# One forward pass through hybrid attention, feed-forward, state-space and latent-attention blocks

A Trainium2 kernel in Tile, and a series of changes to it. Each change is traced through the code, then its result is given.

The kernel carries 512 tokens of width 1024 through a chain of blocks, keeping activations as pairs of F32R tiles: a rounded high half and a low half that holds what the rounding left. Most products are three matmuls in `mm3`, high by high, high by low and low by high, summed in a PSUM bank. Weights arrive by `nc.sync` DMA in `wload` and are split there into `wh` and `wl`, with five slots each. In `block2a` eight groups of state-space heads run through `proj` (group 0 comes from `self.pre` instead), `gate`, `prep` and `core`, each `tr` places a transposed output chunk in `yT`, and `split_out` makes the operand pairs that `gemm_q` multiplies by `ssm_out`. Semaphores come from tracked tile accesses, and a tile takes a slot of its tag only after the tile before it in that slot has had its last access.

## The inputs

The reference program's inputs, by name, type and shape:

~~~text
x: float32 [1, 512, 1024]
mem: float32 [1, 256, 1024]
ln_emb_g: float32 [1024]
ln_emb_b: float32 [1024]
w_in: float32 [1, 1024, 1992]
b_in: float32 [1, 1992]
swa_sinks: float32 [1, 8]
dsa_kv_norm_g: float32 [1, 128]
dsa_w_uk: float32 [1, 8, 128, 64]
dsa_w_uv: float32 [1, 8, 128, 64]
idx_k_ln_g: float32 [1, 64]
idx_k_ln_b: float32 [1, 64]
rel_bias: float32 [32, 16]
w_o: float32 [1, 1024, 1024]
b_o: float32 [1, 1024]
ln1_g: float32 [1, 1024]
ln1_b: float32 [1, 1024]
xa_wq: float32 [1, 1024, 1024]
xa_bq: float32 [1, 1024]
xa_wkv: float32 [1, 1024, 2048]
xa_bkv: float32 [1, 2048]
xa_wo: float32 [1, 1024, 1024]
xa_bo: float32 [1, 1024]
ln2_g: float32 [1, 1024]
ln2_b: float32 [1, 1024]
w_up: float32 [1, 1024, 4096]
b_up: float32 [1, 4096]
w_down: float32 [1, 4096, 1024]
b_down: float32 [1, 1024]
ln3_g: float32 [1, 1024]
ln3_b: float32 [1, 1024]
norm_w_2: float32 [2, 1024]
final_norm_w_2: float32 [1024]
ssm_in_w_2: float32 [1, 1024, 6176]
ssm_conv_w_2: float32 [1, 4, 4096]
ssm_conv_b_2: float32 [1, 4096]
ssm_dt_bias_2: float32 [1, 32]
ssm_A_log_2: float32 [1, 32]
ssm_D_2: float32 [1, 32]
ssm_norm_w_2: float32 [1, 2048]
ssm_out_w_2: float32 [1, 2048, 1024]
mla_in_w_2: float32 [1, 1024, 2752]
mla_q_norm_w_2: float32 [1, 384]
mla_kv_norm_w_2: float32 [1, 256]
mla_uq_w_2: float32 [1, 384, 3072]
mla_ukv_w_2: float32 [1, 256, 4096]
mla_out_w_2: float32 [1, 2048, 1024]
fox_in_w_2: float32 [0, 1024, 8208]
fox_f_bias_2: float32 [0, 16]
fox_out_w_2: float32 [0, 2048, 1024]
dil_in_w_2: float32 [0, 1024, 10240]
dil_out_w_2: float32 [0, 1024, 1024]
~~~

## The kernel

This version passes the check below. Parts that the changes do not touch are left out, as marked.

~~~python
import math
from contextlib import ExitStack
import concourse.bass as bass
import concourse.tile as tile
from concourse import mybir
F32 = mybir.dt.float32
F32R = mybir.dt.float32r
AF = mybir.ActivationFunctionType
ALU = mybir.AluOpType
AX = mybir.AxisListType
P = 128
T = 512
D = 1024
NT = T // P
NEG = -1e30
ALPHA = 2.0 ** 0.25
def f32(ap):
    return ap.bitcast(F32)
class Net:
    def __init__(self, ctx, tc, a):
        self.ctx, self.tc, self.nc, self.a = ctx, tc, tc.nc, a
        self.wp = ctx.enter_context(tc.tile_pool(name="wp", bufs=1))
        self.cp = ctx.enter_context(tc.tile_pool(name="cp", bufs=1))
# ... lines 24 to 30 left out
    def nm(self, s):
        self.n += 1
        return f"{s}_{self.n}"
    def defer(self, f):
        self.late.append(f)
    def flush(self, keep=0, n=99):
        while len(self.late) > keep and n > 0:
            self.late.pop(0)()
            n -= 1
    def banks(self, **tags):
        self.psx.close()
        self.ps = self.psx.enter_context(self.tc.tile_pool(name=self.nm("ps"), bufs=1, space=bass.MemoryType.PSUM, reuse_waits="tile"))
        self.tags = tags
    def bank(self, tag):
        return self.ps.tile([P, 512], F32, tag=tag, name=self.nm(tag), bufs=self.tags[tag])
    def acc(self):
        return self.bank("acc")
    def mm(self):
        return self.bank("mm")
    def pool(self, name, side=None):
        return self.tc.tile_pool(name=name, bufs=1, side=side, reuse_waits="tile")
    def load(self, pool, name, shape, key=None, ap=None, bufs=1, tag=None, eng=None):
        t = pool.tile(shape, F32, tag=tag or name, name=self.nm(name), bufs=bufs)
        (eng or self.nc.scalar).dma_start(t, self.a[key or name] if ap is None else ap)
        return t
    def bcast(self, pool, key, n, bufs=1, tag=None, eng=None):
        return self.load(pool, key, [P, n], ap=self.a[key].to_broadcast([P, n]) if False else self.a[key].partition_broadcast(P), bufs=bufs, tag=tag, eng=eng)
    def consts(self):
        nc = self.nc
        self.ident = self.load(self.cp, "ident", [P, P])
        self.identr = self.cp.tile([P, P], F32R, tag="identr", name="identr")
        nc.vector.tensor_copy(self.identr, self.ident)
        self.mhalf = self.cp.tile([P, 16], F32, tag="mhalf", name="mhalf")
        nc.vector.memset(self.mhalf, -0.5)
        self.eps = {}
        for e in (1e-5, 1e-6):
            self.eps[e] = self.cp.tile([P, 1], F32, tag=f"eps{e}", name=self.nm("eps"))
            nc.vector.memset(self.eps[e], 4 * e)
    def rsq(self, v, n):
        self.nc.gpsimd.tensor_tensor(v, v, self.mhalf[:, :n], op=ALU.pow)
    def nrstd(self, pool, v, n, eps):
        nc = self.nc
        y = pool.tile([P, 2], F32, tag="nr", name=self.nm("nr"), bufs=4)
# ... lines 74 to 78 left out
        nc.vector.scalar_tensor_tensor(v, y1, -3.0, y0, op0=ALU.add, op1=ALU.mult)
    def nbcast(self, pool, key, n, eng=None):
        t = self.bcast(pool, key, n, eng=eng)
        self.nc.gpsimd.tensor_scalar(t, t, -1.0, 1.0, op0=ALU.mult, op1=ALU.mult)
        return t
    def wload(self, ap, n=1024, shape=None, leng=None):
        nc = self.nc
        raw = self.wp.tile([P, 1024], F32, tag="wraw", name=self.nm("wraw"), bufs=3)
        h = self.wp.tile([P, 1024], F32R, tag="wh", name=self.nm("wh"), bufs=5)
        l = self.wp.tile([P, 1024], F32R, tag="wl", name=self.nm("wl"), bufs=5)
        nc.sync.dma_start(raw[:, :n], ap)
        nc.scalar.activation(h[:, :n], raw[:, :n], AF.Copy)
        for o in range(0, n, 512):
            e = slice(o, min(n, o + 512))
            (leng or nc.gpsimd).tensor_tensor(l[:, e], raw[:, e], f32(h[:, e]), op=ALU.subtract)
        return h, l
    def mm3(self, out, aH, aL, bH, bL, first, last):
        mm = self.nc.tensor.matmul
        mm(out, aH, bH, start=first, stop=False, skip_group_check=True)
        mm(out, aH, bL, start=False, stop=False, skip_group_check=True)
        mm(out, aL, bH, start=False, stop=last, skip_group_check=True)
    def split(self, H, L, src, scale=None, bias=None, leng=None):
        nc = self.nc
        if bias is not None and scale is not None:
            raise ValueError
        if bias is not None:
            nc.scalar.activation(H, src, AF.Identity, bias=bias)
            nc.vector.scalar_tensor_tensor(L, src, bias, f32(H), op0=ALU.add, op1=ALU.subtract)
        elif scale is not None:
            nc.scalar.activation(H, src, AF.Copy, scale=scale)
            nc.vector.scalar_tensor_tensor(L, src, scale, f32(H), op0=ALU.mult, op1=ALU.subtract)
        else:
            nc.scalar.activation(H, src, AF.Copy)
            (leng or nc.vector).tensor_tensor(L, src, f32(H), op=ALU.subtract)
    def gemm_s(self, aps, X, evac, ntok=T, pre=(), tags=("mm",), load=None):
        XH, XL = X
        for i, ps in enumerate(pre):
            evac(i, ps[:, :ntok])
        for i in range(len(pre), len(aps)):
            wh, wl = (load or self.wload)(aps[i])
            ps = self.bank(tags[i % len(tags)])
            for k in range(8):
                c = slice(k * P, (k + 1) * P)
                self.mm3(ps[:, :ntok], wh[:, c], wl[:, c], XH[:, k, :ntok], XL[:, k, :ntok], k == 0, k == 7)
            evac(i, ps[:, :ntok])
            self.flush(n=1)
    def gemm_lead(self, aps, X, tags):
        XH, XL = X
        W = [self.wload(ap) for ap in aps]
        pss = [self.bank(tag) for tag in tags]
        for lo in (0, 256):
            q = slice(lo, lo + 256)
            for (wh, wl), ps in zip(W, pss):
                for k in range(8):
                    c = slice(k * P, (k + 1) * P)
                    self.mm3(ps[:, q], wh[:, c], wl[:, c], XH[:, k, q], XL[:, k, q], k == 0, k == 7)
                self.flush(n=1)
            self.flush()
        return pss
    def gemm_m(self, aps, nk, X, evac, nhs=2, nt=NT, tail=4, leng=None):
        XH, XL = X
        nc2 = nk // 2
        for nh in range(nhs):
            accs = [self.acc() for _ in range(nt)]
            last = nh == nhs - 1
            tl = tail if last else 0
            for c in range(nc2 - tl):
                wh, wl = self.wload(aps[nh * nc2 + c], leng=leng)
                for kk in range(2):
                    k = 2 * c + kk
                    n = slice(kk * 512, kk * 512 + 512)
                    for t in range(nt):
                        q = slice(t * P, (t + 1) * P)
                        self.mm3(accs[t], XH[:, k, q], XL[:, k, q], wh[:, n], wl[:, n], k == 0, k == nk - 1)
                        if k == nk - 1:
                            evac(t, nh, accs[t])
            if tl:
                W = [self.wload(aps[nh * nc2 + c], leng=leng) for c in range(nc2 - tl, nc2)]
                for t in range(nt):
                    q = slice(t * P, (t + 1) * P)
                    for ci, (wh, wl) in enumerate(W):
                        for kk in range(2):
                            k = 2 * (nc2 - tl + ci) + kk
                            n = slice(kk * 512, kk * 512 + 512)
                            self.mm3(accs[t], XH[:, k, q], XL[:, k, q], wh[:, n], wl[:, n], k == 0, k == nk - 1)
                    evac(t, nh, accs[t])
                    self.flush(keep=2)
    def gemm_q(self, aps, nk, X, evac, tag="mm", tags=()):
        XH, XL = X
        tags = list(tags)
        bank = lambda: self.bank(tags.pop(0) if tags else tag)
        n4 = nk // 4
        tq = 2 if nk == 8 else 1
        def part(ps, qs, ts, W):
            first = True
            for y, qn in enumerate(qs):
                for k in range(nk):
                    wh, wl = W[y * n4 + k // 4]
                    n = slice((k % 4) * 256, (k % 4) * 256 + 256)
                    for i, t in enumerate(ts):
                        q = slice(t * P, (t + 1) * P)
                        o = (y + i) * 256
                        self.mm3(ps[:, o:o + 256], XH[:, k, q], XL[:, k, q], wh[:, n], wl[:, n], first, k == nk - 1)
                        first = False
        for qn in range(4 - tq):
            W = [self.wload(aps[qn * n4 + c]) for c in range(n4)]
            for ts in ((0, 1), (2, 3)):
                ps = bank()
                part(ps, (qn,), ts, W)
                for i, t in enumerate(ts):
                    evac(t, slice(qn * 256, qn * 256 + 256), ps[:, i * 256:i * 256 + 256], False)
        W = [self.wload(aps[(4 - tq) * n4 + c]) for c in range(tq * n4)]
        for t in range(NT):
            ps = bank()
            part(ps, range(4 - tq, 4), (t,), W)
            evac(t, slice(D - tq * 256, D), ps[:, :tq * 256], True)
            self.flush(keep=2)
    def ln_part(self, pool, t, r, ps, cs):
        if cs.start == 0:
            self.sums[t] = (pool.tile([P, 4], F32, tag="lnsum", name=self.nm("lnsum"), bufs=4), [])
        sm, parts = self.sums[t]
        i = len(parts)
        parts.append(cs)
        self.nc.vector.tensor_tensor_reduce(out=r[:, cs], in0=ps, in1=r[:, cs], scale=1.0, scalar=0.0, op0=ALU.add, op1=ALU.add, accum_out=sm[:, i:i + 1])
    def ln_finish(self, pool, t, r, g, b, eps=1e-5):
        nc = self.nc
        sm, parts = self.sums.pop(t)
        nm = pool.tile([P, 1], F32, tag="lnmu", name=self.nm("lnmu"), bufs=4)
        va = pool.tile([P, 1], F32, tag="lnvar", name=self.nm("lnvar"), bufs=4)
        jk = pool.tile([P, D], F32, tag="jk", name=self.nm("jk"), bufs=1)
# ... lines 209 to 213 left out
        nc.vector.scalar_tensor_tensor(r, r, va, b, op0=ALU.mult, op1=ALU.add)
    def xpose(self, y, XT, t, nk=8, k0=0, tag="mm"):
        nc = self.nc
        q = slice(t * P, (t + 1) * P)
        for kb in range(0, nk, 4):
            m = min(4, nk - kb)
            ps = self.bank(tag)
            for k in range(m):
                nc.tensor.transpose(ps[:, k * P:(k + 1) * P], y[:, (kb + k) * P:(kb + k + 1) * P], self.ident)
            s = ps[:, :m * P].rearrange("p (k c) -> p k c", c=P)
            ks = slice(k0 + kb, k0 + kb + m)
            self.split(XT[0][:, ks, q], XT[1][:, ks, q], s)
    def pair(self, pool, shape, name, bufs=1, tag=None):
        tag = tag or name
        return (pool.tile(shape, F32R, tag=tag + "H", name=self.nm(name + "H"), bufs=bufs),
                pool.tile(shape, F32R, tag=tag + "L", name=self.nm(name + "L"), bufs=bufs))
    def block1(self, dbg):
        nc, a = self.nc, self.a
        ctx = self.sub = ExitStack()
        R = self.R = self.ctx.enter_context(self.pool("R"))
        self.dram = self.ctx.enter_context(self.tc.tile_pool(name="dram", bufs=1, space=bass.MemoryType.DRAM))
        self.hd = [self.dram.tile([P, D], F32, name=f"hd{t}") for t in range(NT)]
# ... lines 236 to 244 left out
        W = [wk(0)]
# ... lines 246 to 257 left out
        for t in range(NT):
            r = res[t]
            st = lnp.tile([P, 2, 6], F32, tag="st", name=self.nm("st"), bufs=2)
            mv = lnp.tile([P, 2], F32, tag="mv", name=self.nm("mv"), bufs=2)
# ... lines 262 to 273 left out
        dp = ctx.enter_context(self.tc.tile_pool(name="dp", bufs=1, space=bass.MemoryType.DRAM))
        usd = dp.tile([8, P, 384], F32, name="usd")
        udd = dp.tile([8, P, 640], F32, name="udd")
# ... lines 277 to 283 left out
        masks = {n: ap.tile([P, (n + 1) * P], F32R, name=f"mk{n}") for n in range(1, NT)}
        snk = self.bcast(ap, "swa_sinks", 8)
        iw = ap.tile([P, NT, 8], F32, name="iw")
# ... lines 287 to 299 left out
        ms = [ap.tile([P, 328], F32, tag="ms", name=self.nm("ms"), bufs=4) for _ in range(NT)]
# ... lines 301 to 310 left out
        cf = ap.tile([P, NT, P], F32, name="cf")
        ikf = ap.tile([P, NT, P], F32, name="ikf")
        ssq = ap.tile([P, NT], F32, name="ssq")
        junk = ap.tile([P, P], F32, name="junk")
        for v in vp:
            nc.gpsimd.memset(f32(v), 0.0)
        st = ap.tile([P, NT, 6], F32, name="ikst")
        mv = ap.tile([P, NT, 2], F32, name="ikmv")
# ... lines 319 to 331 left out
        ikr = ap.tile([P, NT], F32, name="ikr")
# ... lines 333 to 340 left out
        def ev(i, ps):
            H, L = [(x[:, i, :] for x in iq), ka, (x[:, i - 5, :] for x in qa), (x[:, i - 9, :] for x in qb)][0 if i < 4 else 1 if i < 5 else 2 if i < 9 else 3]
            self.split(H, L, ps, bias=bs[:, i:i + 1])
# ... lines 344 to 354 left out
        for n in range(1, NT):
            w = (n + 1) * P
            q = slice(n * P, (n + 1) * P)
            sc = scs[n] = tk.tile([P, w], F32, name=f"sc{n}")
            for h in range(8):
# ... lines 360 to 362 left out
                rl = tk.tile([P, 512], F32, tag="rl", name=self.nm("rl"), bufs=2)
# ... lines 364 to 369 left out
        def rnd():
            for n in range(1, NT):
                m8 = tk.tile([P, 8], F32, tag="m8", name=self.nm("m8"), bufs=4)
# ... lines 373 to 376 left out
        def mask():
            for n in range(1, NT):
                nc.vector.tensor_scalar(masks[n], scs[n], -2e38, NEG, op0=ALU.is_gt, op1=ALU.mult)
# ... lines 380 to 397 left out
        def proj(h):
            half = slice((h % 2) * 64, (h % 2) * 64 + 64)
            uc = slice((h // 2) * P, (h // 2 + 1) * P)
            bt = sp.tile([P, 512], F32, tag="bB", name=self.nm("bB"), bufs=2)
            nc.scalar.dma_start(bt, bass.AP(udd.tensor, udd.offset + h * P * 640 + 127, [[639, P], [1, 512]]))
            ps = self.mm()
            self.mm3(ps, ukH[half, uc], ukL[half, uc], qb[0][half, h // 2, :], qb[1][half, h // 2, :], True, True)
            ql = self.pair(sp, [P, T], "ql", bufs=2)
            self.split(ql[0], ql[1], ps, scale=0.125)
            st[h] = (bt, ql)
        def scores(h, n):
            bt, ql = st[h]
            w = (n + 1) * P
            return self.probs(sp, lambda ps: self.dsa_scores(ql, cT, masks, n, ps, w), w, bt[:, 512 - w:], 1.0)
# ... lines 412 to 435 left out
    def res_tiles(self, ctx, load=False):
        pool = ctx.enter_context(self.pool(self.nm("res")))
        res = [pool.tile([P, D], F32, name=self.nm("res")) for _ in range(NT)]
        if load:
            for t in range(NT):
                self.nc.scalar.dma_start(res[t], self.hd[t])
        return res
    def gemm_ln(self, w, nk, X, ln, nbias, xt, nxt):
        nc = self.nc
        with self.pool(self.nm("lnp")) as lnp:
# ... lines 446 to 460 left out
    def mem_load(self, ctx, rp):
        nc, a = self.nc, self.a
        mp = self.mp = ctx.enter_context(self.pool("mem", "right"))
        self.kd = self.dram.tile([P, 2048], F32, name="kd")
        self.vd = self.dram.tile([P, 2048], F32, name="vd")
        mt = self.mt = self.pair(mp, [P, 8, 256], "mt")
        def memT(i):
            raw = rp.tile([P, 1024], F32, tag="mraw", name=self.nm("mraw"), bufs=2)
# ... lines 469 to 472 left out
    def mem_k(self, W, wk):
        nc, a, mp = self.nc, self.a, self.mp
        def evk(i, ps):
            o = mp.tile([P, 256], F32, tag="ko", name=self.nm("ko"), bufs=3)
            nc.scalar.activation(o, ps, AF.Identity, bias=self.kb[:, i:i + 1])
            nc.sync.dma_start(self.kd[:, i * 256:(i + 1) * 256], o)
        self.gemm_s(range(8), self.mt, evk, ntok=256, tags=("acc",), load=lambda i: W[i] if i < len(W) else wk(i))
    def mem_v(self):
        nc, a, mp = self.nc, self.a, self.mp
        def evv(t, nh, ps):
            o = mp.tile([P, 512], F32, tag="vo", name=self.nm("vo"), bufs=2)
            nc.vector.tensor_tensor(o, ps, self.vb[:, nh * 512:nh * 512 + 512], op=ALU.add)
            nc.sync.dma_start(self.vd[:, t * 1024 + nh * 512:t * 1024 + nh * 512 + 512], o)
        self.gemm_m([a["xa_wv"][i] for i in range(8)], 8, self.mt, evv, nt=2, tail=0)
    def block1b(self, dbg):
# ... lines 488 to 491 left out
        for i, src in enumerate((self.kd, self.vd)):
            for j in range(2):
                raw = xp.tile([P, 1024], F32, tag="kvraw", name=self.nm("kvraw"), bufs=2)
# ... lines 495 to 501 left out
        def evq(i, ps):
            self.split(qT[0][:, i, :], qT[1][:, i, :], ps, bias=bq[:, i:i + 1])
# ... lines 504 to 507 left out
        def scores(h):
            S = xp.tile([P, 4, 256], F32, tag="S", name=self.nm("S"), bufs=2)
            mx = xp.tile([P, 4], F32, tag="mx", name=self.nm("mx"), bufs=3)
            den = xp.tile([P, 4], F32, tag="den", name=self.nm("den"), bufs=3)
# ... lines 512 to 526 left out
        S = scores(0)
        self.gemm_s([a["xa_wq"][i] for i in range(6, 8)], self.xt, lambda i, ps: evq(i + 6, ps))
        ao = self.pair(self.Rb, [P, 8, T], "xb")
        for h in range(4):
            nS = scores(h + 1) if h < 3 else None
            PT = []
# ... lines 533 to 545 left out
            S = nS
# ... lines 547 to 559 left out
        for hf in range(2):
            fT = [self.pair(self.Rb, [P, 8, T], "xb"), self.pair(self.Rc, [P, 4096], "xc")]
            fT[1] = [x.rearrange("p (k t) -> p k t", t=T) for x in fT[1]]
            def evu(i, ps):
                r = fp.tile([P, T], F32, tag="rl", name=self.nm("rl"), bufs=2)
# ... lines 565 to 587 left out
            F = [_Cat([f[x][:, k, :] for f in fT for k in range(8)]) for x in range(2)]
# ... lines 589 to 596 left out
    def rms(self, pool, r, w, ss=None, out=None):
        nc = self.nc
        un = pool.tile([P, D], F32, tag="un", name=self.nm("un"), bufs=2)
        if ss is None:
            ss = pool.tile([P, 1], F32, tag="ss", name=self.nm("ss"), bufs=4)
            nc.scalar.activation(un, r, AF.Square, accum_out=ss)
        self.nrstd(pool, ss, D, 1e-6)
        for i, h in enumerate((slice(0, D),) if out is None else (slice(0, 512), slice(512, D))):
            nc.vector.scalar_tensor_tensor(un[:, h], r[:, h], ss, w[:, h], op0=ALU.mult, op1=ALU.mult)
            if out is not None:
                (nc.sync, nc.scalar)[i].dma_start(out[:, h], un[:, h])
        return un
    def rms_part(self, pool, t, r, ps, cs, last):
        nc = self.nc
        if cs.start == 0:
            self.sums[t] = (pool.tile([P, 4], F32, tag="sq", name=self.nm("sq"), bufs=4), [])
# ... lines 613 to 616 left out
        jk = pool.tile([P, 256], F32, tag="jk", name=self.nm("jk"), bufs=1)
        nc.scalar.activation(jk, r[:, cs], AF.Square, accum_out=sm[:, i:i + 1])
        if last:
            ss = pool.tile([P, 1], F32, tag="ss", name=self.nm("ss"), bufs=4)
            nc.vector.tensor_reduce(out=ss, in_=sm, axis=AX.X, op=ALU.add)
            return ss
    def swa(self, c2, mix, qa, ka, vp, snk, usd, fill):
        nc = self.nc
        sp = c2.enter_context(self.pool("swa"))
        nsnk = sp.tile([P, 8], F32, name="nsnk")
        nc.vector.tensor_scalar_mul(nsnk, snk, -1.0)
        heads = [(pr, kv) for pr in range(4) for kv in range(2)]
        def scores(pr, kv):
            h = pr + 4 * kv
            half = slice(kv * 64, kv * 64 + 64)
            bt = sp.tile([P, 256], F32, tag="bA", name=self.nm("bA"), bufs=2)
            nc.scalar.dma_start(bt, bass.AP(usd.tensor, usd.offset + h * P * 384 + 127, [[383, P], [1, 256]]))
            Ss = []
            for n0 in (0, 2):
                ps = self.bank("sc")
                S = sp.tile([P, 2, 256], F32, tag="S", name=self.nm("S"), bufs=4)
                mx = sp.tile([P, 2], F32, tag="mx", name=self.nm("mx"), bufs=4)
                den = sp.tile([P, 2], F32, tag="den", name=self.nm("den"), bufs=4)
                es = sp.tile([P, 2], F32, tag="es", name=self.nm("es"), bufs=4)
# ... lines 641 to 659 left out
        S = scores(*heads[0])
        for x, (pr, kv) in enumerate(heads):
# ... lines 662 to 664 left out
            PT = self.pair(sp, [P, 896], "PTA", bufs=2)
# ... lines 666 to 682 left out
            S = nS
    def rows_load(self, ap):
        return (self.load(ap, "bk_swa", [32, 384]), self.load(ap, "bk_dsa", [32, 640]), self.load(ap, "ng_swa", [8, 384]),
                self.load(ap, "ng_dsa", [8, 640]), self.load(ap, "rel_bias", [32, 16]))
# ... lines 687 to 704 left out
    def probs(self, sp, scores, w, bias, scale):
# ... lines 706 to 708 left out
        S = sp.tile([P, 512], F32, tag="S", name=self.nm("S"), bufs=6)
        mx = sp.tile([P, 1], F32, tag="mx", name=self.nm("mx"), bufs=8)
        den = sp.tile([P, 1], F32, tag="den", name=self.nm("den"), bufs=8)
# ... lines 712 to 717 left out
    def probs_t(self, S, n, PT):
        w = (n + 1) * P
        pt = self.bank("tr")
        for j in range(n + 1):
            c = slice(j * P, (j + 1) * P)
            self.nc.tensor.transpose(pt[:, c], S[:, c], self.ident)
        d = []
        for x in PT:
            b = x[:, n * P:(n + 1) * P]
            d.append(b if n == 0 else bass.AP(b.tensor, b.offset, [b.ap[0], [384, n + 1], [1, P]]))
        self.split(d[0], d[1], pt[:, :w] if n == 0 else pt[:, :w].rearrange("p (j c) -> p j c", c=P))
    def attn_pipeline(self, sp, nh, proj, scores, out):
        proj(0)
        S = [scores(0, n) for n in range(NT)]
        for h in range(nh):
            PT = self.pair(sp, [P, 1664], "PT", bufs=2)
# ... lines 734 to 736 left out
            for n in range(NT):
                if h + 1 < nh:
                    nS.append(scores(h + 1, n))
                self.probs_t(S[n], n, PT)
            out(h, PT)
            S = nS
    def attn_pv(self, po, V, PT, vs):
        for j in range(NT):
            o = slice(j * 512, j * 384 + 512)
            self.mm3(po[:, j * P:], V[0][:, j, vs], V[1][:, j, vs], PT[0][:, o], PT[1][:, o], j == 0, j == 3)
    def block2a(self, dbg):
        nc, a, u = self.nc, self.a, self.u
        self.rcc.close()
        ctx = self.sub = ExitStack()
        hp = ctx.enter_context(self.pool("ssmc"))
        tri = self.load(hp, "tri", [P, P])
        dt = hp.tile([P, NT, 32], F32, name="dt")
        acum = hp.tile([P, NT, 32], F32, name="acum")
        ea = hp.tile([P, NT, 32], F32, name="ea")
        wde = hp.tile([P, NT, 32], F32, name="wde")
        dec = hp.tile([P, NT, 32], F32, name="dec")
        acd = self.dram.tile([P, P], F32, name="acd")
        cw = self.load(hp, "conv_w", [P, 32, 4])
        cb = self.load(hp, "conv_b", [P, 32])
        nwg = self.load(hp, "ssm_norm_w", [P, 16])
        nc.gpsimd.tensor_scalar(cw, cw, 0.5, 1.0, op0=ALU.mult, op1=ALU.mult)
        nc.gpsimd.tensor_scalar(cb, cb, 0.5, 1.0, op0=ALU.mult, op1=ALU.mult)
        yp = self.pair(self.Rb, [P, 8, T], "xb")
        yT = [f32(x) for x in yp]
        gp = ctx.enter_context(self.pool("ssmg"))
        v4 = lambda v: v.rearrange("p t (h d) -> p t h d", d=64)
        w4 = lambda v: v.rearrange("p (h d) -> p h d", d=64)
        G = [{"xbc": [], "zs": []} for _ in range(9)]
        def conv(g, i, ps):
            m = 4 * g + i
            o = gp.tile([P, T], F32, tag="xbc", name=self.nm("xbc"), bufs=5)
            nc.scalar.activation(o, ps, AF.Identity, bias=cb[:, m:m + 1], scale=cw[:, m, 3:4])
            for j in range(1, 4):
                nc.vector.scalar_tensor_tensor(o[:, j:], ps[:, :T - j], cw[:, m, 3 - j:4 - j], o[:, j:], op0=ALU.mult, op1=ALU.add)
            th = gp.tile([P, T], F32, tag="th", name=self.nm("th"), bufs=1)
            nc.scalar.activation(th, o, AF.Tanh)
            nc.vector.scalar_tensor_tensor(o, th, 1.0, o, op0=ALU.add, op1=ALU.mult)
            G[g]["xbc"].append(o)
        def proj(g, i):
            if g < 8:
                self.gemm_s([a["ssm_xbc"][4 * g + i]], u, lambda _, ps: conv(g, i, ps))
        def gate(g, tp):
            if g == 8:
                return
            if tp == 0:
                G[g]["zw"] = [self.wload(a["ssm_z"][2 * g + c]) for c in range(2)]
            pz = self.mm()
            for k in range(8):
                wh, wl = G[g]["zw"][k // 4]
                n = slice((k % 4) * 256, (k % 4) * 256 + 256)
                for i in range(2):
                    q = slice((2 * tp + i) * P, (2 * tp + i + 1) * P)
                    self.mm3(pz[:, i * 256:i * 256 + 256], u[0][:, k, q], u[1][:, k, q], wh[:, n], wl[:, n], k == 0 and i == 0, k == 7)
            z = gp.tile([P, 2, 256], F32, tag="zs", name=self.nm("zs"), bufs=4)
            pz = pz.rearrange("p (t c) -> p t c", c=256)
            nc.scalar.activation(z, pz, AF.Tanh, scale=0.5)
            nc.vector.scalar_tensor_tensor(z, z, 1.0, pz, op0=ALU.add, op1=ALU.mult)
            G[g]["zs"].append(z)
        def prep(g):
            if g == 8:
                return
            d = G[g]
            xbc = d["xbc"]
            hs = slice(4 * g, 4 * g + 4)
            dsk = self.load(gp, "dsk", [P, 4], ap=a["ssm_D"][hs].partition_broadcast(P), bufs=2)
            BT = self.pair(gp, [P, T], "BT", bufs=1)
            CT = d["CT"] = self.pair(gp, [P, T], "CT", bufs=2)
            self.split(BT[0], BT[1], xbc[0], leng=nc.gpsimd)
            self.split(CT[0], CT[1], xbc[1], leng=nc.gpsimd)
            ps = self.bank("px")
            for c in range(NT):
                q = slice(c * P, (c + 1) * P)
                self.mm3(ps[:, q], BT[0][:, q], BT[1][:, q], CT[0][:, q], CT[1][:, q], c == 0, c == 3)
            cbm = d["cbm"] = gp.tile([P, NT, P], F32, tag="cbm", name=self.nm("cbm"), bufs=2)
            nc.vector.tensor_tensor(cbm, ps.rearrange("p (c t) -> p c t", t=P), tri.unsqueeze(1).to_broadcast([P, NT, P]), op=ALU.mult)
            ps = self.bank("px")
            for c in range(3):
                nc.tensor.transpose(ps[:, c * P:(c + 1) * P], xbc[0][:, c * P:(c + 1) * P], self.ident)
            Bt = d["Bt"] = self.pair(gp, [P, 3 * P], "Bt")
            self.split(Bt[0], Bt[1], ps[:, :3 * P])
            xk = gp.tile([P, NT, 256], F32, tag="xk", name=self.nm("xk"), bufs=1)
            for tp in range(2):
                px = self.bank("px")
                for m in range(4):
                    nc.tensor.transpose(px[:, m * P:(m + 1) * P], xbc[2 + m % 2][:, (2 * tp + m // 2) * P:(2 * tp + m // 2 + 1) * P], self.ident)
                nc.scalar.activation(xk[:, 2 * tp:2 * tp + 2, :], px.rearrange("p (t c) -> p t c", c=256), AF.Copy)
            bc = lambda v, n: v[:, :n, hs].unsqueeze(3).to_broadcast([P, n, 4, 64])
            xd = gp.tile([P, NT, 256], F32, tag="xd", name=self.nm("xd"), bufs=1)
            XX = d["X"] = gp.tile([P, NT, 2, 256], F32R, tag="X", name=self.nm("X"), bufs=1)
            for tp in range(2):
                t2 = slice(2 * tp, 2 * tp + 2)
                nc.vector.tensor_tensor(v4(xd[:, t2, :]), v4(xk[:, t2, :]), dt[:, t2, hs].unsqueeze(3).to_broadcast([P, 2, 4, 64]), op=ALU.mult)
                self.split(XX[:, t2, 0, :], XX[:, t2, 1, :], xd[:, t2, :])
            xw = gp.tile([P, NT, 256], F32, tag="xd", name=self.nm("xw"), bufs=1)
            W = d["W"] = self.pair(gp, [P, 3, 256], "W", bufs=1)
            nc.gpsimd.tensor_tensor(v4(xw[:, 0:3, :]), v4(xk[:, 0:3, :]), bc(wde, 3), op=ALU.mult)
            self.split(W[0], W[1], xw[:, 0:3, :])
            y0 = d["y0"] = gp.tile([P, NT, 256], F32, tag="y0", name=self.nm("y0"), bufs=1)
            nc.gpsimd.tensor_tensor(v4(y0), v4(xk), dsk.unsqueeze(1).unsqueeze(3).to_broadcast([P, NT, 4, 64]), op=ALU.mult)
        def core(g, c):
# ... lines 842 to 846 left out
            Dm = gp.tile([P, 4, P], F32, tag="Dm", name=self.nm("Dm"), bufs=3)
# ... lines 848 to 852 left out
            M = self.pair(gp, [P, 4, P], "M", bufs=2)
            self.split(M[0], M[1], Dm)
            py = self.bank("py")
            if c:
                E = self.pair(gp, [P, 256], "E", bufs=2)
                self.split(E[0], E[1], d["st"])
                po = self.bank("po")[:, :256]
                self.mm3(po, CT[0][:, q], CT[1][:, q], E[0], E[1], True, True)
            for h in range(4):
                dd = slice(h * 64, h * 64 + 64)
                o = py[:, h * P:(h + 1) * P]
                nc.tensor.matmul(o, M[0][:, h, :], XX[:, c, :, dd], start=h == 0, stop=False, skip_group_check=True)
                nc.tensor.matmul(o[:, 0:64], M[1][:, h, :], XX[:, c, 0, dd], start=False, stop=True, skip_group_check=True)
            if c < NT - 1:
                pst = self.bank("px")
                self.mm3(pst[:, :256], Bt[0][:, q], Bt[1][:, q], W[0][:, c, :], W[1][:, c, :], True, True)
                sn = gp.tile([P, 256], F32, tag="st", name=self.nm("st"), bufs=2)
                if c == 0:
                    nc.vector.tensor_copy(sn, pst[:, :256])
                else:
                    nc.gpsimd.tensor_tensor(w4(sn), w4(d["st"]), ch(dec), op=ALU.mult)
                    nc.vector.tensor_tensor(sn, pst[:, :256], sn, op=ALU.add)
                d["st"] = sn
            y = d["y0"][:, c, :]
            py4 = py.rearrange("p (h x d) -> p h x d", x=2, d=64)
            for x in range(2):
                nc.vector.tensor_tensor(w4(y), py4[:, :, x, :], w4(y), op=ALU.add)
            if c:
                yo = gp.tile([P, 256], F32, tag="yo", name=self.nm("yo"), bufs=1)
# ... lines 882 to 884 left out
            ss = gp.tile([P, 1], F32, tag="gss", name=self.nm("gss"), bufs=4)
            sqj = gp.tile([P, 256], F32, tag="yo", name=self.nm("sqj"), bufs=1)
# ... lines 887 to 890 left out
            def tr():
                pt = self.bank("px")
                for i in range(2):
                    nc.tensor.transpose(pt[:, i * P:(i + 1) * P], y[:, i * P:(i + 1) * P], self.ident)
                k = (2 * g) % 8
                dst = yT[g // 4][:, k:k + 2, q]
                src = pt[:, :256].rearrange("p (k c) -> p k c", c=P)
                if g < 4:
                    nc.scalar.activation(dst, src, AF.Copy)
                else:
                    ys = y.rearrange("p (k c) -> p k c", c=P)
                    nc.scalar.activation(ys, src, AF.Copy)
                    nc.sync.dma_start(dst, ys)
            d[f"tr{c}"] = tr
        for i, ps in enumerate(self.pre):
            conv(0, i, ps)
        self.banks(mm=2, px=3, py=2, po=1)
        self.ssm_dt(gp, dt, acum, ea, wde, dec, tri, acd)
        gate(0, 0)
        self.flush(n=1)
        self.flush(n=1)
        prep(0)
        for g in range(8):
            proj(g + 1, 0)
            proj(g + 1, 1)
            core(g, 0)
            core(g, 1)
            G[g]["tr0"]()
            proj(g + 1, 2)
            proj(g + 1, 3)
            gate(g, 1)
            core(g, 2)
            core(g, 3)
            prep(g + 1)
            G[g]["tr1"]()
            gate(g + 1, 0)
            G[g]["tr2"]()
            G[g]["tr3"]()
        self.flush()
        ctx.close()
        self.Rc = self.rcc.enter_context(self.pool("Rc", "right"))
        jp = ctx.enter_context(self.pool("ssmj"))
        yd = self.pair(self.R, [P, 8, T], "xa")
        Y = self.split_out(yp, lambda k: [x[:, k, :] for x in yd], self.Rb, "xbH", scale=nwg)
        res = self.res_tiles(ctx, load=True)
        nw = self.nbcast(jp, "norm_w1", D)
        xt = [x.rearrange("p (k t) -> p k t", t=T) for x in self.pair(self.Rc, [P, 4096], "xc")]
        def evo(t, cs, ps, last):
            ss = self.rms_part(jp, t, res[t], ps, cs, last)
            if last:
                nc.sync.dma_start(self.hd[t], res[t])
                un = self.rms(jp, res[t], nw, ss)
                self.defer(lambda: self.xpose(un, xt, t, tag="px"))
        self.gemm_q([a["ssm_out"][i] for i in range(16)], 16, Y, evo, tags=('mm', 'mm', 'py', 'py'))
        self.pre = self.gemm_lead([a["mla_z"][i] for i in range(4)], xt, ("py", "py", "mm", "mm"))
        self.u = xt
        if self.stop == "ssm":
            for t in range(NT):
                dbg[f"r4_{t}"] = res[t]
    def ssm_dt(self, gp, dt, acum, ea, wde, dec, tri, acd):
        nc, a, u = self.nc, self.a, self.u
        scr = gp.tile([P, NT, 256], F32, tag="y0", name=self.nm("dts"), bufs=1).rearrange("p t c -> p (t c)")
        sl = [scr[:, x * P:(x + 1) * P] for x in range(8)]
        t3 = lambda x: x.rearrange("p (t h) -> p t h", h=32)
        wh, wl = self.wload(a["ssm_dtw"], n=256)
        ps = self.mm()
# ... lines 957 to 959 left out
        raw = gp.tile([P, 4, P], F32, tag="Dm", name=self.nm("dtraw"), bufs=3).rearrange("p h t -> p (h t)")[0:32, :]
        nc.scalar.activation(raw, ps[0:32, :], AF.Copy)
        pt = self.mm()
        for t in range(NT):
            nc.tensor.transpose(pt[:, t * 32:t * 32 + 32], raw[:, t * P:(t + 1) * P], self.ident[0:32, 0:32])
        db, na = sl[7][:, 0:32], sl[7][:, 32:64]
        nc.scalar.dma_start(db, a["ssm_dt_bias"].partition_broadcast(P))
        nc.scalar.dma_start(na, a["ssm_A_log"].partition_broadcast(P))
        bc = lambda v: v.unsqueeze(1).to_broadcast([P, NT, 32])
        nc.scalar.activation(na, na, AF.Exp)
        nc.vector.tensor_scalar_mul(na, na, -1.0)
        v, e, z, z2, q = [t3(x) for x in sl[:5]]
        nc.vector.tensor_tensor(v, pt[:, :P].rearrange("p (t h) -> p t h", h=32), bc(db), op=ALU.add)
        nc.vector.scalar_tensor_tensor(e, v, -1.0, v, op0=ALU.mult, op1=ALU.min)
        nc.scalar.activation(e, e, AF.Exp)
# ... lines 975 to 984 left out
        nc.vector.tensor_tensor(v, dt, bc(na), op=ALU.mult)
        self.defer(lambda: self.ssm_cum(sl, v, dt, acum, ea, wde, dec, tri, acd))
    def ssm_cum(self, sl, v, dt, acum, ea, wde, dec, tri, acd):
        nc, a = self.nc, self.a
# ... lines 989 to 1009 left out
    def block2b(self, dbg):
# ... lines 1011 to 1019 left out
        zd = self.dram.tile([P, 16, T], F32, name="zd")
        with self.pool("mlain") as ip:
            def evz(i, ps):
                z = ip.tile([P, T], F32, tag="z", name=self.nm("z"), bufs=3)
                nc.scalar.activation(z, ps, AF.Silu)
                nc.sync.dma_start(zd[:, i, :], z)
# ... lines 1026 to 1037 left out
            krf = ip.tile([P, NT, P], F32, name="krf")
            for t in range(NT):
                p1, p2 = accs[t], acc2[t // 2][:, (t % 2) * 256:(t % 2) * 256 + 256]
                cn = ip.tile([P, 640], F32, tag="cn", name=self.nm("cn"), bufs=4)
                ss = ip.tile([P, 2], F32, tag="css", name=self.nm("css"), bufs=4)
# ... lines 1043 to 1049 left out
                kx = ip.tile([P, 64], F32, tag="kx", name=self.nm("kx"), bufs=2)
# ... lines 1051 to 1053 left out
                def tr(cn=cn, t=t):
                    self.xpose(cn[:, :384], cq, t, nk=3, tag="acc")
                    self.xpose(cn[:, 384:], ckv, t, nk=2, tag="acc")
# ... lines 1057 to 1070 left out
        VV = self.pair(self.Rb, [P, 8, T], "xb")
# ... lines 1072 to 1075 left out
        def rotq(b):
# ... lines 1077 to 1088 left out
            for tp in range(2):
# ... lines 1090 to 1096 left out
                for i in range(2):
                    t = 2 * tp + i
                    src = pq[:, i * 256:i * 256 + 256].rearrange("p (h d) -> p h d", d=64)
                    ro = hp.tile([P, 4, 2, 64], F32, tag="ro", name=self.nm("ro"), bufs=2)
# ... lines 1101 to 1103 left out
        def proj(h):
            b, hh = h // 4, h % 4
            if h == 0:
                rotq(0)
            if hh == 0:
                st["v"] = self.wload(a["mla_v"][b])
            if hh % 2 == 0:
                st["qw"] = self.wload(a["mla_qn"][h // 2], n=768)
                st["kw"] = self.wload(a["mla_kn"][h // 2], n=512)
                wh, wl = st["v"]
                vb = (h // 2) % 2
                V = [x[:, 2 * vb:2 * vb + 2, :].rearrange("p a (b c) -> p (a b) c", c=256) for x in VV]
                for tp in range(2):
                    pv = self.mm()
                    for k in range(2):
                        n = slice(k * 512 + (hh // 2) * 256, k * 512 + (hh // 2) * 256 + 256)
                        for i in range(2):
                            q = slice((2 * tp + i) * P, (2 * tp + i + 1) * P)
                            self.mm3(pv[:, i * 256:i * 256 + 256], ckv[0][:, k, q], ckv[1][:, k, q], wh[:, n], wl[:, n], k == 0 and i == 0, k == 1)
                    self.split(V[0][:, 2 * tp:2 * tp + 2, :], V[1][:, 2 * tp:2 * tp + 2, :], pv.rearrange("p (t c) -> p t c", c=256))
                st["V"] = V
            qh, ql = st["qw"]
            kh, kl = st["kw"]
            zt = hp.tile([P, T], F32, tag="zt", name=self.nm("zt"), bufs=2)
            nc.scalar.dma_start(zt, zd[:, h, :])
            ps = self.mm()
            for k in range(3):
                c = slice((hh % 2) * 384 + k * P, (hh % 2) * 384 + (k + 1) * P)
                self.mm3(ps, qh[:, c], ql[:, c], cq[0][:, k, :], cq[1][:, k, :], k == 0, k == 2)
            qn = self.pair(hp, [P, T], "qn", bufs=2)
            self.split(qn[0], qn[1], ps)
            ps = self.mm()
            for k in range(2):
                c = slice((hh % 2) * 256 + k * P, (hh % 2) * 256 + (k + 1) * P)
                self.mm3(ps, kh[:, c], kl[:, c], ckv[0][:, k, :], ckv[1][:, k, :], k == 0, k == 1)
            kn = self.pair(hp, [P, T], "kn", bufs=2)
            self.split(kn[0], kn[1], ps)
            self.flush()
            st[h] = (qn, kn, zt, st["V"], st["qr", b][hh])
            if hh == 2 and b < 3:
                rotq(b + 1)
        def scores(h, n):
# ... lines 1146 to 1148 left out
            def mms(ps):
                self.mm3(ps[:, :w], qn[0][:, q], qn[1][:, q], kn[0][:, :w], kn[1][:, :w], True, False)
                nc.tensor.matmul(ps[:, :w], qr[:, q], kr[1][:, :w], start=False, stop=False, skip_group_check=True)
                nc.tensor.matmul(ps[:, :w], qr[64:, q], kr[0][64:, :w], start=False, stop=True, skip_group_check=True)
            return self.probs(hp, mms, w, dmask[:, 512 - w:], sc)
        def out(h, PT):
            _, _, zt, V, _ = st[h]
            po = self.bank("pv")
            self.attn_pv(po, V, PT, slice((h % 2) * P, (h % 2 + 1) * P))
            if h < 8:
                nc.vector.tensor_tensor(oT[0][:, h, :], po, zt, op=ALU.mult)
            else:
                nc.vector.tensor_tensor(zt, po, zt, op=ALU.mult)
                nc.sync.dma_start(oT[1][:, h - 8, :], zt)
        self.attn_pipeline(hp, 16, proj, scores, out)
        ctx.close()
        free = (0, 1, 4, 5, 2, 3, 6, 7)
        O = self.split_out(op, lambda k: [x[:, free[k], :] for x in VV], self.R, "xaH")
        jp = ctx.enter_context(self.pool("mlaj"))
        res = self.res_tiles(ctx, load=True)
        nw = self.nbcast(jp, "final_norm_w", D)
        def evo(t, cs, ps, last):
            ss = self.rms_part(jp, t, res[t], ps, cs, last)
            if last:
                self.rms(jp, res[t], nw, ss, out=self.out[t * P:(t + 1) * P, :])
        self.gemm_q([a["mla_out"][i] for i in range(16)], 16, O, evo)
    def split_out(self, src, dst, pool, tag, scale=None):
        S = [f32(x) for x in src]
        H1 = None
        H, L = [], []
        for k in range(16):
            if k < 8:
                h, l = dst(k)
            else:
                if H1 is None:
                    H1 = pool.tile([P, 8, T], F32R, tag=tag, name=self.nm(tag), bufs=1)
                h, l = H1[:, k - 8, :], src[1][:, k - 8, :]
            self.split(h, l, S[k // 8][:, k % 8, :], scale=None if scale is None else scale[:, k:k + 1])
            H.append(h)
            L.append(l)
        return _Cat(H), _Cat(L)
    def rope(self, pool, out, x, cs, sn, nh):
        nc = self.nc
        t = pool.tile([P, nh, 32], F32, tag=f"rt{nh}", name=self.nm("rt"), bufs=2)
        t2 = pool.tile([P, nh, 32], F32, tag=f"rt{nh}", name=self.nm("rt"), bufs=2)
# ... lines 1194 to 1199 left out
        nc.vector.tensor_tensor(out[:, :, 32:64], out[:, :, 32:64], t2, op=ALU.add)
class _Cat:
    def __init__(self, parts):
        self.parts = parts
    def __getitem__(self, i):
        p, k, q = i
        return self.parts[k][p, q]
def host(inp):
    import numpy as np
    g = lambda k: np.ascontiguousarray(np.asarray(inp[k]))
    c = np.ascontiguousarray
    o = {}
# ... lines 1212 to 1304 left out
def s_tiles(w):
    import numpy as np
    K, M = w.shape
    return np.ascontiguousarray(w.reshape(K // P, P, M // P, P).transpose(2, 1, 0, 3).reshape(M // P, P, K))
def m_tiles(w):
    import numpy as np
    K, N = w.shape
    return np.ascontiguousarray(w.reshape(K // 256, 2, P, N // 512, 512).transpose(3, 0, 2, 1, 4).reshape(N // 512 * (K // 256), P, 1024))
STOPS = {"block1": ("win", "swa", "dsa", "ln1"), "block1b": ("ln2", "ffn"), "block2a": ("ssm",)}
def q_tiles(w):
    import numpy as np
    K, N = w.shape
    return np.ascontiguousarray(w.reshape(K // 512, 4, P, N // 256, 256).transpose(3, 0, 2, 1, 4).reshape(N // 256 * (K // 512), P, 1024))
def build(tc, a, out, dbg=None, stop=None):
    with ExitStack() as ctx:
        n = Net(ctx, tc, a)
# ... lines 1321 to 1329 left out
def kernel(**inputs):
# ... lines 1331 to 1335 left out
    aps = {k[3:]: nc.dram_tensor(k, v.shape, F32, kind="ExternalInput").ap() for k, v in arrays.items()}
    out = nc.dram_tensor("out_0_dram", [T, D], F32, kind="ExternalOutput").ap()
# ... lines 1338 to 1342 left out
~~~

## The check

Each version is built for the chip and then run in the instruction-level simulator with its race detector on. The run must end, and the outputs must be finite and agree with the reference within bounds. A version can fail by a data race (a PSUM bank conflict among them), a semaphore race, a deadlock, NaN or inf, wrong values, a read of memory that it has not written, or a refusal by the build. The simulator fills memory that was never written with NaN and refuses most reads of bytes that still belong to an earlier tile. Tile gives a tile its slot at its first write; tiles of one tag take their slots in the order in which the code first writes them, while other ready work may be reordered; a deadlock over slots is found when the kernel is built.

## Change 1, to the kernel above

~~~diff
--- before.py
+++ after.py
@@ -163,10 +163,8 @@
                             self.mm3(accs[t], XH[:, k, q], XL[:, k, q], wh[:, n], wl[:, n], k == 0, k == nk - 1)
                     evac(t, nh, accs[t])
                     self.flush(keep=2)
-    def gemm_q(self, aps, nk, X, evac, tag="mm", tags=()):
+    def gemm_q(self, aps, nk, X, evac, tag="mm"):
         XH, XL = X
-        tags = list(tags)
-        bank = lambda: self.bank(tags.pop(0) if tags else tag)
         n4 = nk // 4
         tq = 2 if nk == 8 else 1
         def part(ps, qs, ts, W):
@@ -183,13 +181,13 @@
         for qn in range(4 - tq):
             W = [self.wload(aps[qn * n4 + c]) for c in range(n4)]
             for ts in ((0, 1), (2, 3)):
-                ps = bank()
+                ps = self.bank(tag)
                 part(ps, (qn,), ts, W)
                 for i, t in enumerate(ts):
                     evac(t, slice(qn * 256, qn * 256 + 256), ps[:, i * 256:i * 256 + 256], False)
         W = [self.wload(aps[(4 - tq) * n4 + c]) for c in range(tq * n4)]
         for t in range(NT):
-            ps = bank()
+            ps = self.bank(tag)
             part(ps, range(4 - tq, 4), (t,), W)
             evac(t, slice(D - tq * 256, D), ps[:, :tq * 256], True)
             self.flush(keep=2)
@@ -758,7 +756,6 @@
         acd = self.dram.tile([P, P], F32, name="acd")
         cw = self.load(hp, "conv_w", [P, 32, 4])
         cb = self.load(hp, "conv_b", [P, 32])
-        nwg = self.load(hp, "ssm_norm_w", [P, 16])
         nc.gpsimd.tensor_scalar(cw, cw, 0.5, 1.0, op0=ALU.mult, op1=ALU.mult)
         nc.gpsimd.tensor_scalar(cb, cb, 0.5, 1.0, op0=ALU.mult, op1=ALU.mult)
         yp = self.pair(self.Rb, [P, 8, T], "xb")
@@ -893,14 +890,7 @@
                 for i in range(2):
                     nc.tensor.transpose(pt[:, i * P:(i + 1) * P], y[:, i * P:(i + 1) * P], self.ident)
                 k = (2 * g) % 8
-                dst = yT[g // 4][:, k:k + 2, q]
-                src = pt[:, :256].rearrange("p (k c) -> p k c", c=P)
-                if g < 4:
-                    nc.scalar.activation(dst, src, AF.Copy)
-                else:
-                    ys = y.rearrange("p (k c) -> p k c", c=P)
-                    nc.scalar.activation(ys, src, AF.Copy)
-                    nc.sync.dma_start(dst, ys)
+                nc.scalar.activation(yT[g // 4][:, k:k + 2, q], pt[:, :256].rearrange("p (k c) -> p k c", c=P), AF.Copy)
             d[f"tr{c}"] = tr
         for i, ps in enumerate(self.pre):
             conv(0, i, ps)
@@ -930,8 +920,9 @@
         ctx.close()
         self.Rc = self.rcc.enter_context(self.pool("Rc", "right"))
         jp = ctx.enter_context(self.pool("ssmj"))
+        nwg = self.load(jp, "ssm_norm_w", [P, 16])
         yd = self.pair(self.R, [P, 8, T], "xa")
-        Y = self.split_out(yp, lambda k: [x[:, k, :] for x in yd], self.Rb, "xbH", scale=nwg)
+        Y = self.split_out(yp, lambda k: [x[:, k, :] for x in yd], self.Rb, "xbH", scale=nwg, low=jp)
         res = self.res_tiles(ctx, load=True)
         nw = self.nbcast(jp, "norm_w1", D)
         xt = [x.rearrange("p (k t) -> p k t", t=T) for x in self.pair(self.Rc, [P, 4096], "xc")]
@@ -941,7 +932,7 @@
                 nc.sync.dma_start(self.hd[t], res[t])
                 un = self.rms(jp, res[t], nw, ss)
                 self.defer(lambda: self.xpose(un, xt, t, tag="px"))
-        self.gemm_q([a["ssm_out"][i] for i in range(16)], 16, Y, evo, tags=('mm', 'mm', 'py', 'py'))
+        self.gemm_q([a["ssm_out"][i] for i in range(16)], 16, Y, evo)
         self.pre = self.gemm_lead([a["mla_z"][i] for i in range(4)], xt, ("py", "py", "mm", "mm"))
         self.u = xt
         if self.stop == "ssm":
@@ -1172,7 +1163,7 @@
             if last:
                 self.rms(jp, res[t], nw, ss, out=self.out[t * P:(t + 1) * P, :])
         self.gemm_q([a["mla_out"][i] for i in range(16)], 16, O, evo)
-    def split_out(self, src, dst, pool, tag, scale=None):
+    def split_out(self, src, dst, pool, tag, scale=None, low=None):
         S = [f32(x) for x in src]
         H1 = None
         H, L = [], []
@@ -1182,7 +1173,8 @@
             else:
                 if H1 is None:
                     H1 = pool.tile([P, 8, T], F32R, tag=tag, name=self.nm(tag), bufs=1)
-                h, l = H1[:, k - 8, :], src[1][:, k - 8, :]
+                    L1 = src[1] if low is None else low.tile([P, 8, T], F32R, name=self.nm("yL"))
+                h, l = H1[:, k - 8, :], L1[:, k - 8, :]
             self.split(h, l, S[k // 8][:, k % 8, :], scale=None if scale is None else scale[:, k:k + 1])
             H.append(h)
             L.append(l)
~~~

`gemm_q` takes every bank from one tag, `tr` activates straight into `yT` for all groups, `nwg` loads into `jp`, and `split_out` puts the second low half in a `jp` tile. Two things are to be checked: whether every operand `gemm_q` reads as F32R has only writers the build accepts for it, and whether `nwg` and the `yL` tile find room in `jp` for their whole lives.

`gemm_q` multiplies `Y` by `wh` and `wl`. `wload` writes both weight halves into `F32R` tiles. For `k < 8` the halves of `Y` are the `F32R` pair `yd`; for `k >= 8` they are `H1` and `L1`, and with `low=jp` `L1` is the new `F32R` tile `yL`. `split` writes all of these through `F32R` outputs. The activation in `tr` writes `yT`, an F32 view of `yp`, and `split` reads that tile as `S`; `yp` is not among the matmul operands. Each operand is thus written as F32R.

`nwg` takes 64 bytes per partition and `yL` takes 8 * 512 * 4 = 16384, under two tags of `jp`, so they share no bytes. The space belonged to `hp` and `gp`, whose uses stand before `ctx.close()`, so neither first write waits on later code. `jp` then needs about 29 KiB, `res` 16 and `Rc` 32, together 77 KiB, where the printed tiles of `gp` alone took 86. Both tiles have room and stay until their last reads.

Verdict: it passes the check.

Result: the version passed the check.

## Change 2, to the kernel above

~~~diff
--- before.py
+++ after.py
@@ -763,6 +763,7 @@
         nc.gpsimd.tensor_scalar(cb, cb, 0.5, 1.0, op0=ALU.mult, op1=ALU.mult)
         yp = self.pair(self.Rb, [P, 8, T], "xb")
         yT = [f32(x) for x in yp]
+        Y = []
         gp = ctx.enter_context(self.pool("ssmg"))
         v4 = lambda v: v.rearrange("p t (h d) -> p t h d", d=64)
         w4 = lambda v: v.rearrange("p (h d) -> p h d", d=64)
@@ -893,8 +894,12 @@
                 for i in range(2):
                     nc.tensor.transpose(pt[:, i * P:(i + 1) * P], y[:, i * P:(i + 1) * P], self.ident)
                 k = (2 * g) % 8
+                src = pt[:, :256].rearrange("p (k c) -> p k c", c=P)
+                if g == 7:
+                    for i in range(2):
+                        self.split(*[x[:, q] for x in Y[k + 8 + i]], src[:, i, :], scale=nwg[:, k + 8 + i:k + 9 + i])
+                    return
                 dst = yT[g // 4][:, k:k + 2, q]
-                src = pt[:, :256].rearrange("p (k c) -> p k c", c=P)
                 if g < 4:
                     nc.scalar.activation(dst, src, AF.Copy)
                 else:
@@ -910,15 +915,33 @@
         self.flush(n=1)
         self.flush(n=1)
         prep(0)
+        def split_first():
+            yd = self.pair(self.R, [P, 8, T], "xa")
+            for k in range(8):
+                Y.append([x[:, k, :] for x in yd])
+                self.split(*Y[k], yT[0][:, k, :], scale=nwg[:, k:k + 1])
+            H1 = self.Rb.tile([P, 8, T], F32R, tag="xbH", name=self.nm("xbH"), bufs=1)
+            for k in range(8):
+                Y.append([H1[:, k, :], yp[1][:, k, :]])
+        def split_second():
+            for k in range(8, 14):
+                self.split(*Y[k], yT[1][:, k - 8, :], scale=nwg[:, k:k + 1])
         for g in range(8):
             proj(g + 1, 0)
             proj(g + 1, 1)
+            if g == 7:
+                gate(7, 1)
+            if g == 7:
+                split_first()
+            if g == 7:
+                split_second()
             core(g, 0)
             core(g, 1)
             G[g]["tr0"]()
             proj(g + 1, 2)
             proj(g + 1, 3)
-            gate(g, 1)
+            if g < 7:
+                gate(g, 1)
             core(g, 2)
             core(g, 3)
             prep(g + 1)
@@ -930,8 +953,7 @@
         ctx.close()
         self.Rc = self.rcc.enter_context(self.pool("Rc", "right"))
         jp = ctx.enter_context(self.pool("ssmj"))
-        yd = self.pair(self.R, [P, 8, T], "xa")
-        Y = self.split_out(yp, lambda k: [x[:, k, :] for x in yd], self.Rb, "xbH", scale=nwg)
+        Y = [_Cat([y[x] for y in Y]) for x in range(2)]
         res = self.res_tiles(ctx, load=True)
         nw = self.nbcast(jp, "norm_w1", D)
         xt = [x.rearrange("p (k t) -> p k t", t=T) for x in self.pair(self.Rc, [P, 4096], "xc")]
@@ -941,7 +963,7 @@
                 nc.sync.dma_start(self.hd[t], res[t])
                 un = self.rms(jp, res[t], nw, ss)
                 self.defer(lambda: self.xpose(un, xt, t, tag="px"))
-        self.gemm_q([a["ssm_out"][i] for i in range(16)], 16, Y, evo, tags=('mm', 'mm', 'py', 'py'))
+        self.gemm_q([a["ssm_out"][i] for i in range(16)], 16, Y, evo, tags=('mm', 'mm', 'py'))
         self.pre = self.gemm_lead([a["mla_z"][i] for i in range(4)], xt, ("py", "py", "mm", "mm"))
         self.u = xt
         if self.stop == "ssm":
~~~

The output split moves into the last group of the loop, `tr` of that group splits straight from PSUM, `gate(7, 1)` moves earlier, and `gemm_q` gets one `py` tag fewer. Two things are to be checked: whether every read of the earlier `xa` tiles precedes the first write of `yd`, and whether all sixteen entries of `Y` are split exactly once, after their sources are complete.

The earlier activations are read in this block as `u`, by `ssm_dt`, `proj` and `gate`. `proj` does nothing for group 8, so its last work is `proj(7, 3)` in iteration 6, which also runs `gate(7, 0)`. In iteration 7 `gate(7, 1)` stands before `split_first()`, and `gate(8, 0)` returns at once. Every read of `u` precedes the first write of `yd`, so the `xa` slots pass on without a forward wait.

Groups 0 to 3 fill the eight blocks of `yT[0]`, and groups 4 to 6 fill blocks 0 to 5 of `yT[1]`; all their `tr` calls end by iteration 6. `split_first` splits entries 0 to 7 and appends the rest. `H1` takes the `xbH` slot after the last read of `yp[0]`. `split_second` splits entries 8 to 13, each low half replacing its own source after the activation has read it. For group 7 `k` is 6, so `tr` splits `Y[14]` and `Y[15]` from PSUM, one slice `q` in each of `tr0` to `tr3`, all before `Y` is rebound. 8 + 6 + 2 makes 16.

Verdict: it passes the check.

Result: the version passed the check.

## Change 3, on top of change 1

~~~diff
--- before.py
+++ after.py
@@ -756,6 +756,7 @@
         acd = self.dram.tile([P, P], F32, name="acd")
         cw = self.load(hp, "conv_w", [P, 32, 4])
         cb = self.load(hp, "conv_b", [P, 32])
+        nwg = self.load(hp, "ssm_norm_w", [P, 16])
         nc.gpsimd.tensor_scalar(cw, cw, 0.5, 1.0, op0=ALU.mult, op1=ALU.mult)
         nc.gpsimd.tensor_scalar(cb, cb, 0.5, 1.0, op0=ALU.mult, op1=ALU.mult)
         yp = self.pair(self.Rb, [P, 8, T], "xb")
@@ -920,7 +921,6 @@
         ctx.close()
         self.Rc = self.rcc.enter_context(self.pool("Rc", "right"))
         jp = ctx.enter_context(self.pool("ssmj"))
-        nwg = self.load(jp, "ssm_norm_w", [P, 16])
         yd = self.pair(self.R, [P, 8, T], "xa")
         Y = self.split_out(yp, lambda k: [x[:, k, :] for x in yd], self.Rb, "xbH", scale=nwg, low=jp)
         res = self.res_tiles(ctx, load=True)
~~~

The load of `nwg` moves from pool `jp`, opened after `ctx.close()`, to pool `hp`, opened at the start of `block2a`. Two things are to be checked: whether the first write of the `yL` tile in `jp` can get its slot without waiting on reads of `nwg` that come later, and whether `nwg` keeps its bytes until the last `split` in `split_out`.

`hp` is the first pool of `ctx`; `ctx.close()` ends it and `jp` opens on its bytes. Before `nwg`, `hp` holds `tri`, five `[P, NT, 32]` tiles and `cw` at 512 bytes each and `cb` at 128, so `nwg` lies at 3712 to 3776. `yL`, the first tile asked of `jp`, spans 16384 bytes across it. Its first write is the vector op of `split` at `k` 8, which must wait for the release of `nwg`. That op itself reads `nwg[:, 8:9]` as `scale`, and `k` 9 to 15 read it later. It waits for itself.

`nwg` does keep its bytes to its last read, and this closes the circle. Products with `k >= 8` cannot finish, since their third matmul reads `yL`. The first two banks stay open and hold both `mm` slots, so the third waits. Two `wh` tiles of the first quarter and three of the second hold all five slots. The fourth of the second quarter cannot be written, so its `wraw` stays, and two from the third quarter fill the three `wraw` slots.

Verdict: it deadlocks.

Result: the version deadlocked.

~~~text
DeadlockException: Deadlock detected!
Tile mm_2097_12334 (needed by I-12335, InstMatmult from kernel.py::97) is waiting for a slot of tag 'mm' of pool 'ps_1272' (bufs=2); all of that tag's slots are held by mm_2075_12096, mm_2080_12201.
Tile wh_2095_12328 (needed by I-12331, InstActivation from kernel.py::90) is waiting for a slot of tag 'wh' of pool 'wp' (bufs=5); all of that tag's slots are held by wh_2070_12083, wh_2073_12090, wh_2086_12307, wh_2089_12314, wh_2092_12321.
Tile wraw_2109_12554 (needed by I-12557, InstDMACopy from kernel.py::89) is waiting for a slot of tag 'wraw' of pool 'wp' (bufs=3); all of that tag's slots are held by wraw_2094_12327, wraw_2103_12540, wraw_2106_12547.
If the tiles on a line above must be live at the same time, raise bufs= for their tag or give some of them another tag.
[cut]
~~~

## Change 4, on top of change 1

~~~diff
--- before.py
+++ after.py
@@ -890,7 +890,14 @@
                 for i in range(2):
                     nc.tensor.transpose(pt[:, i * P:(i + 1) * P], y[:, i * P:(i + 1) * P], self.ident)
                 k = (2 * g) % 8
-                nc.scalar.activation(yT[g // 4][:, k:k + 2, q], pt[:, :256].rearrange("p (k c) -> p k c", c=P), AF.Copy)
+                dst = yT[g // 4][:, k:k + 2, q]
+                src = pt[:, :256].rearrange("p (k c) -> p k c", c=P)
+                if g < 4:
+                    nc.scalar.activation(dst, src, AF.Copy)
+                else:
+                    ys = y.rearrange("p (k c) -> p k c", c=P)
+                    nc.scalar.activation(ys, src, AF.Copy)
+                    nc.sync.dma_start(dst, ys)
             d[f"tr{c}"] = tr
         for i, ps in enumerate(self.pre):
             conv(0, i, ps)
~~~

For groups 4 to 7, `tr` now activates the transposed block into `y` and copies it to `yT` by a `nc.sync` DMA, instead of activating into `yT` directly. Two things are to be checked: whether the `y0` slot stays with its group until that DMA has read it, and whether the DMA's data is in `yT[1]` before `split_out` reads it.

`y` is `d["y0"][:, c, :]`, and tag `y0` has one slot. `prep(g + 1)` writes the next `y0` ahead of `tr1`, `tr2` and `tr3` of group `g` in the code. That write gets the slot only after every access of the old tile: the transposes, the activation into `ys`, and the DMA that reads `ys`. Those later calls do not wait on it. They need `y`, a `px` bank and `yT[1]`, and the `px` tiles of `prep` are emptied into `cbm`, `Bt` and `xk`, which do not need the new `y0`. No circle forms. The activation overwrites `y` only after both transposes have read it.

For `g` 4 to 7 `k` is 0, 2, 4 and 6, so 16 DMAs of two blocks by 128 tokens fill all of `yT[1]`. It is a view of `yp[1]`, which `split` reads as `S[1]`, so those reads wait on each DMA. The Trainium skill's page "DMA: Bandwidth & Descriptors" says the full count of 16 means all data has landed. The low halves go to `yL`, so `yp[1]` is then only read.

Verdict: it passes the check.

Result: the version passed the check.

## Change 5, on top of change 2

~~~diff
--- before.py
+++ after.py
@@ -953,7 +953,8 @@
         ctx.close()
         self.Rc = self.rcc.enter_context(self.pool("Rc", "right"))
         jp = ctx.enter_context(self.pool("ssmj"))
-        Y = [_Cat([y[x] for y in Y]) for x in range(2)]
+        yd = self.pair(self.R, [P, 8, T], "xa")
+        Y = self.split_out(yp, lambda k: [x[:, k, :] for x in yd], self.Rb, "xbH", scale=nwg)
         res = self.res_tiles(ctx, load=True)
         nw = self.nbcast(jp, "norm_w1", D)
         xt = [x.rearrange("p (k t) -> p k t", t=T) for x in self.pair(self.Rc, [P, 4096], "xc")]
~~~

After the loop, `Y` is built by a fresh `yd` pair and a call of `split_out` on `yp`, instead of from the pieces already split in the loop. Two things are to be checked: whether `yp[1]` holds unsplit values when `split_out` reads it, and whether `yp[0]` still owns its `xbH` slot at that read.

`split_first` lists `yp[1][:, k, :]` as the low half of entries 8 to 15. `split_second` splits entries 8 to 13 from `yT[1]`, a view of that same tile, so the vector op leaves `src * scale - H` where each value stood. For group 7 `tr` puts the low parts of entries 14 and 15 into blocks 6 and 7. These writes stand before the new `split_out`, and the tracked accesses order its reads behind them. `S[1]` then holds eight blocks of rounding residues and no unsplit value. `split_out` scales the residues by `nwg` a second time and splits them into a fresh `H1` and `yp[1]`.

`yp[0]` is read for `k < 8` after the code's first `H1`. The single `xbH` slot is freed only after every access of `yp[0]`, so that `H1` waits for these reads, which need only `yp[0]`, `nwg` and a free `xa` slot. Entries 0 to 7 are right.

In `gemm_q` eight of the sixteen contraction blocks carry residues. All bytes read are written, so nothing is refused, but half of the input to `ssm_out` is lost.

Verdict: it gives wrong values.

Result: the version gave wrong values.

~~~text
output 0 (1, 512, 1024): relative error 1.172e+00 (under 2e-2 is asked for); farthest at (0, 500, 803): 10.010199546813965 for -7.439466953277588
~~~

## Change 6, on top of change 2

~~~diff
--- before.py
+++ after.py
@@ -894,12 +894,8 @@
                 for i in range(2):
                     nc.tensor.transpose(pt[:, i * P:(i + 1) * P], y[:, i * P:(i + 1) * P], self.ident)
                 k = (2 * g) % 8
+                dst = yT[g // 4][:, k:k + 2, q]
                 src = pt[:, :256].rearrange("p (k c) -> p k c", c=P)
-                if g == 7:
-                    for i in range(2):
-                        self.split(*[x[:, q] for x in Y[k + 8 + i]], src[:, i, :], scale=nwg[:, k + 8 + i:k + 9 + i])
-                    return
-                dst = yT[g // 4][:, k:k + 2, q]
                 if g < 4:
                     nc.scalar.activation(dst, src, AF.Copy)
                 else:
~~~

The branch of `tr` for the last group that splits PSUM into `Y` is removed, so that group goes through `y` and a DMA into `yT[1]` like groups 4 to 6. Two things are to be checked: whether the last two column blocks of `H1` are written before `gemm_q` reads them, and whether the last two blocks of `yp[1]` hold scaled low parts by then.

`split_first` appends `H1[:, k, :]` as the high half of entries 8 to 15 without writing it. `split_second` covers `range(8, 14)`, which is blocks 0 to 5 of `H1`. For group 7 `k` is 6, and `tr` now sends its result through `ys` to `yT[1][:, 6:8, q]`, which is `yp[1]`. Blocks 6 and 7 of `H1` get no writer. `H1` sits in the single `xbH` slot that `yp[0]` held, so those blocks still carry what group 3 put there.

`_Cat` maps `XH[:, 14, q]` to `H1[:, 6, q]`. The first bank passes `k` 0 to 13, and at `k` 14 `mm(out, aH, bH, ...)` reads bytes that belong to the earlier tile, which the simulator refuses.

Blocks 6 and 7 of `yp[1]` are a second fault: they hold full, unscaled values and not `src * scale - H`. `mm3` reads `aL` only in its third matmul, so `H1` is met first. Without the refusal, the product would multiply group 3's values by the wrong weights.

Verdict: it reads memory that it has not written, or goes out of bounds.

Result: the version read memory that it had not written, or went out of bounds.

~~~text
RuntimeError: Attempt to read data for sbuf tensor xbH_2007_11849 (id: 1535) accessed memory that's potentially conflicting with
  - xbH_1262_7818 (line 228, 
~~~
